# A change to a kernel

A Trainium2 kernel in raw Bass. Each change is traced through the code before it is run; then its result is given, and at the end why.

## The inputs

From the reference program:

~~~python
D_MODEL = 1024
BATCH = 1
SEQ = 512
DEPTH = 1
CHUNK = 64
Q_BLOCK = 128
EPS = 1e-6
H_A = 4
DH_A = 64
W_A = H_A * 2 * DH_A
H_B = 8
DH_B = 64
W_B = H_B * DH_B
H_I = 4
D_I = 64
TOPK_MAX = 256
N_MEM = 256
H_X = 4
DH_X = D_MODEL // H_X
N_GROUPS = 4
EXP_PER_GROUP = 8
N_EXPERTS = N_GROUPS * EXP_PER_GROUP
TOP_K_INNER = 2
D_EXPERT = 512
MOE_BLOCK = 256
IN_WIDTHS = (H_A * 2 * DH_A, H_A * 2 * DH_A, H_A * 2 * DH_A, H_B * DH_B, DH_B, DH_B, H_I * D_I, D_I, H_I)
D_IN = sum(IN_WIDTHS)
IN_SPLITS = tuple(sum(IN_WIDTHS[:i + 1]) for i in range(len(IN_WIDTHS) - 1))
kernel_name = "hybrid_diff_dsa_hiermoe_block"
_drawn_inputs = setup_inputs
def setup_inputs(seed: int = 0) -> dict:
    key = jax.random.key(seed)
    ks = jax.random.split(key, 32)
    def nrm(k, shape, scale):
        return jax.random.normal(k, shape, jnp.float32) * scale
    def gain(k, shape):
        return 1.0 + 0.02 * jax.random.normal(k, shape, jnp.float32)
    L, D = DEPTH, D_MODEL
    return {
        "x": nrm(ks[0], (BATCH, SEQ, D), 1.0),
        "mem": nrm(ks[1], (BATCH, N_MEM, D), 1.0),
        "mix_norm": gain(ks[2], (L, D)),
        "w_in": nrm(ks[3], (L, D, D_IN), D ** -0.5),
        "lam_q1": nrm(ks[4], (L, DH_A), 0.1),
        "lam_k1": nrm(ks[5], (L, DH_A), 0.1),
        "lam_q2": nrm(ks[6], (L, DH_A), 0.1),
        "lam_k2": nrm(ks[7], (L, DH_A), 0.1),
        "diff_subln": gain(ks[8], (L, 2 * DH_A)),
        "w_branch_a": nrm(ks[9], (L, W_A, D), W_A ** -0.5),
        "w_branch_b": nrm(ks[10], (L, W_B, D), W_B ** -0.5),
        "w_gate": nrm(ks[11], (L, D, 2 * D), D ** -0.5),
        "b_gate": nrm(ks[12], (L, 2 * D), 0.02),
        "w_out": nrm(ks[13], (L, D, D), D ** -0.5),
        "cross_norm": gain(ks[14], (L, D)),
        "mem_norm": gain(ks[15], (L, D)),
        "w_cq": nrm(ks[16], (L, D, D), D ** -0.5),
        "w_ckv": nrm(ks[17], (L, D, 2 * D), D ** -0.5),
        "w_co": nrm(ks[18], (L, D, D), D ** -0.5),
        "ffn_norm": gain(ks[19], (L, D)),
        "w_group": nrm(ks[20], (L, D, N_GROUPS), D ** -0.5),
        "b_group": nrm(ks[21], (L, N_GROUPS), 0.01),
        "w_router": nrm(ks[22], (L, D, N_EXPERTS), D ** -0.5),
        "b_router": nrm(ks[23], (L, N_EXPERTS), 0.01),
        "w1": nrm(ks[24], (L, N_EXPERTS, D, D_EXPERT), D ** -0.5),
        "w3": nrm(ks[25], (L, N_EXPERTS, D, D_EXPERT), D ** -0.5),
        "w2": nrm(ks[26], (L, N_EXPERTS, D_EXPERT, D), D_EXPERT ** -0.5),
        "final_norm": gain(ks[27], (D,)),
    }
def setup_inputs(seed=0):
    import zlib
    import numpy as np
    out = dict(_drawn_inputs(seed))
    spreads = {}
    factors = {'lam_q2': 2.759,
     'b_gate': 4.429,
     'cross_norm': 6.169,
     'mem_norm': 8.0,
     'b_group': 56.736,
     'b_router': 33.808,
     'final_norm': 9.706,
     'ffn_norm': 8.0}
    for name, (base, spread) in spreads.items():
        noise = np.random.default_rng([zlib.crc32(name.encode()), seed]).standard_normal(out[name].shape)
        drawn = base * np.exp(spread * noise) if base else spread * noise
        out[name] = __import__('jax').numpy.asarray(drawn.astype(out[name].dtype))
    for name, factor in factors.items():
        out[name] = (out[name] * factor).astype(out[name].dtype)
    return out
~~~

## The kernel

This version passes the check below. Parts that the changes do not touch are left out, as marked.

~~~python
import collections
import math
import concourse.bass as bass
from concourse import mybir
EPS = 1e-6
D = 1024
SEQ = 512
P = 128
KT = D // P
TT = SEQ // P
CHUNK = 64
H_A, DH_A = 4, 64
H_B, DH_B = 8, 64
# ... lines 14 to 16 left out
MT = N_MEM // P
H_X = 4
DH_X = D // H_X
# ... lines 20 to 36 left out
def build(nc, x, mem, mix_norm, w_in, lam_q1, lam_k1, lam_q2, lam_k2, diff_subln, w_branch_a, w_branch_b,
# ... lines 38 to 65 left out
    eraw = [at(f"eraw{s}", [P, 2 * WCH], f32, a) for s, a in enumerate(E_SLOTS)]
# ... lines 67 to 72 left out
    xf = at("xf", [P, TT, D], f32, R_A, 16 * KB)
    gates = at("gates", [P, 2 * KT, SEQ], f32, R_B)
    junk_raw = at("junk_raw", [P, D], f32, R_RAW, 44 * KB)
    junk_c = at("junk_c", [P, D], f32, R_C, 36 * KB)
    hn = at("hn", [P, TT, D], f32, R_B)
    qc_hi, qc_lo = (at(f"qc_{n}", [P, 2, 2, SEQ], f32r, R_B, 8 * KB * i) for i, n in enumerate(("hi", "lo")))
# ... lines 79 to 92 left out
    mrow = at("mrow", [P, MT, D], f32, R_C)
# ... lines 94 to 97 left out
    vc_hi = at("vc_hi", [P, MT, D], f32r, R_C, 32 * KB)
    vc_lo = at("vc_lo", [P, MT, D], f32r, R_RAW, 24 * KB)
    oT_hi = at("oT_hi", [P, KT, SEQ], f32r, R_C, 16 * KB)
    fT = at("fT", [P, KT, SEQ], f32, R_C, 16 * KB)
    gain_o = at("gain_o", [P, D], f32, R_C, 4 * KB)
# ... lines 103 to 112 left out
    xrow = at("xrow", [P, TT, D], f32, R_H)
    ya = at("ya", [P, TT, 512], f32, R_H)
    h = at("h", [P, TT, D], f32, R_H)
    blk = at("blk", [P, D], f32, R_C, 16 * KB)
# ... lines 117 to 121 left out
    Yh = at("Yh", [P, D], f32r, R_C)
    Yl = at("Yl", [P, D], f32r, R_C, 32 * KB)
    S = at("S", [P, SEQ], f32r, R_C, 39 * KB)
    h_hi = at("h_hi", [P, TT, D], f32r, E_SLOTS[7])
    h_lo = at("h_lo", [P, TT, D], f32r, E_SLOTS[8])
    o_rows = at("o_rows", [P, TT, D], f32, E_SLOTS[6])
# ... lines 128 to 133 left out
    spare = [at(f"spare{k}", [P, 512], f32, R_C, (28, 32, 0, 2)[k] * KB) for k in range(4)]
    slot_row = at("slot_row", [P, TOPK, SEQ], f32, R_C, 12 * KB)
    junk_t = at("junk_t", [P, D], f32, R_C, 8 * KB)
# ... lines 137 to 141 left out
    Yo = at("Yo", [BLK, D], f32, R_C, 28 * KB)
# ... lines 143 to 149 left out
    slot_i, low_i = (at(n, [P, TOPK * TT], i32, R_C, 23 * KB + 32 * i) for i, n in enumerate(("slot_i", "low_i")))
    low_f, pair_f = (at(n, [P, TOPK * TT], f32, R_C, 23 * KB + 64 + 32 * i) for i, n in enumerate(("low_f", "pair_f")))
# ... lines 152 to 185 left out
    ss = small("ss", [P, 16])
    rs = small("rs", [P, 16])
    nw = small("nw", [P, 16])
    vv = small("vv", [P, 16])
    sqr = small("sqr", [P, 16])
# ... lines 191 to 237 left out
    xrows = nc.dram_tensor("xrows", (SEQ, D), f32).ap()
    ps = [nc.alloc_psum_tensor(f"ps{b}", [P, 512], f32) for b in range(8)]
# ... lines 240 to 252 left out
        for half in (0, 1):
# ... lines 254 to 272 left out
    CH_CV = [tm_chunks(wckv, D + 512 * n) for n in (0, 1)]
# ... lines 274 to 280 left out
    for n, (_, parts) in enumerate(chunks):
# ... lines 282 to 404 left out
    steps += [("norm", "h2"), ("rank",), ("x_at",)]
    use, fills = {}, [0]
    def fill(*key):
        use[key] = (fills[0] % 8, fills[0] // 8)
# ... lines 409 to 438 left out
    bank_uses = [max([n + 1 for b, n in use.values() if b == bank] or [0]) for bank in range(8)]
    sem = nc.alloc_semaphore
# ... lines 441 to 444 left out
    spare_loaded, rows_used, gather_begun = sem("spare_loaded"), sem("rows_used"), sem("gather_begun")
# ... lines 446 to 451 left out
    n_sum, n_mean, n_root, n_out = (sem(n) for n in ("norm_sum", "norm_mean", "norm_root", "norm_out"))
# ... lines 453 to 465 left out
    comb_made, comb_added = sem("comb_made"), sem("comb_added")
    over_loaded, over_pe, over_act, over_dve = (sem(f"over_{n}") for n in ("loaded", "pe", "act", "dve"))
    xf_pooled = sem('xf_pooled')
    xf_stored, x_tab, x_found = sem("xf_stored"), sem("x_tab"), sem("x_found")
    diag_made, rows_made, gate_tab, gates_found = sem("diag_made"), sem("rows_made"), sem("gate_tab"), sem("gates_found")
    rows_spread = sem("rows_spread")
    cleared = sem("cleared")
    over_seen, over_clear, over_tab, over_chain = sem("over_seen"), sem("over_clear"), sem("over_tab"), sem("over_chain")
    over_found, over_x, over_link = sem("over_found"), sem("over_x"), sem("over_link")
    over_read = sem("over_read")
    last_loaded = [sem(f"last_loaded{i}") for i in (0, 1)]
    odd_spread, pairs_known, x_halves, x_firsts = (sem(n) for n in ("odd_spread", "pairs_known", "x_halves", "x_firsts"))
    u_half, gain_halved, out_done = (sem(n) for n in ("u_half", "gain_halved", "out_done"))
    out_scaled = [sem(f"out_scaled{t}") for t in range(TT)]
# ... lines 480 to 486 stand in the diff
        NORM_NO[name] = roots[0] + 1
        roots[0] += {"x": TT // 2, "h2": TT, "out": TT // 2}.get(name, 1)
        NORMS[name] = tiles
        OUT_UPTO[name] = sum(NORMS.values())
        SUM_UPTO[name] = sum(n for a, n in NORMS.items() if a != "ya")
    T_NO = {}
    for s in steps:
        if s[0] in ("xT", "yT", "mT", "cT") or s[0] == "av" and UNITS[s[1]][0] == "B":
            T_NO[s] = len(T_NO) + 1
    def kv(qt):
        return P * (qt + 1)
    halves = [s[1] for s in steps if s[0] == "tm" and s[3] == 0]
    def used_when(n):
        if n in halves:
# ... lines 501 to 515 left out
    SEQ_W = []
# ... lines 517 to 521 left out
    W_AT = {ec: n for n, ec in enumerate(SEQ_W)}
# ... lines 523 to 526 left out
    SPARED = SEQ_W[8]
    REFILL_ROWS = [slice(0, 1), slice(1, 2), slice(2, 4)]
    LOADS, PLACE, LAST_OF = [], {}, {}
    dmas, took = collections.Counter(), [0]
    def take(units, pieces=(None,)):
        slot, half = took[0] // 2 % NS, took[0] % 2
# ... lines 533 to 537 left out
        for i, ec in enumerate(units):
            PLACE[ec] = slot, half + i, half, 16 * dmas[slot, half]
            LAST_OF[slot, half + i] = W_AT[ec] + 1
    for e, c in SEQ_W:
        if e % 2 or c % 2:
            continue
        if (e // 2, c // 2) in HALVED:
            for unit in ((e, c), (e + 1, c), (e, c + 1), (e + 1, c + 1)):
                if unit in SEQ_W[-2:]:
                    take([unit], [slice(0, 1), slice(1, 2)])
                elif unit != SPARED:
# ... lines 549 to 554 left out
    REFILL = next(n for n, load in enumerate(LOADS) if load[-1])
# ... lines 556 to 565 left out
    LANE_BANK = [7, 3]
    LANE_AT = 8
# ... lines 568 to 573 left out
    def expert_src(e, c, n):
        v = (w1v, w3v, w2v)[c // 2]
        if c >= 4 and isinstance(e, int) and e // 2 == NPAIR - 1:
            v = w2v_last
        rows = 4 if c < 4 else 2
        k = slice(rows * (c % 2), rows * (c % 2 + n))
        if isinstance(e, int):
            return v[e, :, k]
        return v[bass.ds(e, 1), :, k].rearrange("e p k n -> (e p) k n")
    def row_tile(kk):
        return slice(kk, D, 8)
    def hidden_tile(ff, p=0):
        return slice(P * ff, P * ff + P) if p == NPAIR - 1 else slice(ff, DE, 4)
    def unit_rows(e, c, k):
        if (e, c) == SPARED:
            return spare[k][:, :]
        slot, half, _, _ = PLACE[e, c]
        return eraw[slot][:, WCH * half + 512 * k:WCH * half + 512 * k + 512]
    def place_view(slot, start, c, n):
        return eraw[slot][:, start:start + WCH * n].rearrange("p (k n) -> p k n", n=512 if c < 4 else D)
    block = nc.Block()
    with block:
        @block.sync
        def _(sp):
# ... lines 598 to 603 left out
            for i, v in enumerate((lam_q1, lam_k1, lam_q2, lam_k2)):
# ... lines 605 to 612 left out
            def load_units(n):
                slot, half, e, c, halves, rows, _ = LOADS[n]
                dst, src = place_view(slot, WCH * half, c, halves), expert_src(e, c, halves)
# ... lines 616 to 625 left out
            for s in steps:
                if s == ("norm", "h2"):
# ... lines 628 to 630 left out
                    sp.dma_start(gain_o[:, :], final_norm.partition_broadcast(P)).then_inc(gain_loaded, 16)
# ... lines 632 to 642 left out
                        load_chunk(s[1] + RING - 1)
                elif s == ("cscore", H_X - 1):
                    b, n = use["fm", CH_CQ[-1], 1]
                    sp.wait_ge(bank_full[b], n + 1)
                    load_place(0)
            for n, places in ((3, (0, 1)), (4, (2,))):
                sp.wait_ge(w_lo, [c for c in range(NCH) if c % RING in places][-1] + 1)
                load_place(n)
            sp.wait_ge(*used_when(CH_CO[1]))
            load_place(5)
            b, n = use["tm", CH_CO[1], TT - 1]
            sp.wait_ge(bank_full[b], n + 1)
            load_place(6)
            sp.wait_ge(route_exp, 1)
# ... lines 657 to 666 stand in the diff
                if n < REFILL + 4:
                    sp.wait_ge(rows_used, 2 * LOADS[n][-2].stop)
                else:
                    sp.wait_ge(e_wused, LOADS[n][-1])
                load_units(n)
            sp.wait_ge(slots_done, 1)
            n_over = sp.value_load(over_i[0:1, 0:1], min_val=0, max_val=MAX_OVER)
            for t in range(TT):
                sp.wait_ge(out_scaled[t], 1)
                sp.dma_start(out[0, P * t:P * t + P, :], o_rows[:, t, :]).then_inc(out_done, 16)
            with sp.If(n_over > 0):
                with sp.Fori(NE, n_over + NE) as i:
                    e = sp.value_load(over_i[0:1, bass.ds(i - (NE - 1), 1)], min_val=0, max_val=NE - 1)
                    sp.wait_ge(e_wused, len(SEQ_W))
                    sp.wait_ge(over_pe, i * 5 - (NE * 5 - 1))
                    for c in range(6):
                        sp.dma_start(place_view(c // 2, WCH * (c % 2), c, 1), expert_src(e, c, 1)).then_inc(over_loaded, 16)
                sp.wait_ge(out_done, 16 * TT)
                sp.wait_ge(lane_stored, 16)
                for t in range(TT):
                    sp.wait_ge(out_again, t + 1)
# ... lines 688 to 690 left out
            sp.wait_ge(lane_stored, 16)
        @block.gpsimd
        def _(pool):
            links = [0]
            def link(ins):
                links[0] += 1
                ins.then_inc(pool_chain, 1)
                pool.wait_ge(pool_chain, links[0])
# ... lines 699 to 727 left out
            def take_pair(p):
                pool.memset(blk[:, :], 0.0).then_inc(cleared, 1)
# ... lines 730 to 732 left out
                    pool.wait_ge(xf_pooled, 16)
                    pool.wait_ge(x_found, 1)
                pool.indirect_dma_start(out=blk[:, :], out_offset=None, in_=xrows,
                                        in_offset=bass.IndirectOffsetOnAxis(ap=x_at[:, p:p + 1], axis=0),
                                        bounds_check=SEQ - 1, oob_is_err=False).then_inc(blk_loaded, 16)
                if p == 0:
                    pool.memset(mark[:, :], 0.0).then_inc(gather_begun, 1)
            pool.wait_ge(onehots, 1)
            take_pair(0)
            pool.wait_ge(xt_done, 1)
            take_pair(1)
            for p in range(2, NPAIR):
                pool.wait_ge(xt_done, p)
                take_pair(p)
# ... lines 747 to 753 stand in the diff
            with pool.If(n_over > 0):
                pool.wait_ge(lane_stored, 16)
                with pool.Fori(NE, n_over + NE) as i:
                    pool.wait_ge(over_found, i - (NE - 1))
                    pool.sem_inc(over_seen, 1)
                    pool.memset(blk[0:BLK, :], 0.0).then_inc(over_clear, 1)
                    pool.wait_ge(over_clear, i - (NE - 1))
                    pool.sem_inc(over_seen, 1)
                    pool.indirect_dma_start(out=blk[0:BLK, :], out_offset=None, in_=xrows,
                                            in_offset=bass.IndirectOffsetOnAxis(ap=cur_i[:, 0:1], axis=0),
                                            bounds_check=SEQ - 1, oob_is_err=False).then_inc(over_x, 16)
        @block.scalar
        def _(act):
            def tile_of(*key):
# ... lines 768 to 775 left out
            def root(name, c, step=0):
                act.wait_ge(n_mean, NORM_NO[name] + step)
                act.activation(sqr[:, c], vv[:, c], ACT.Sqrt).then_inc(n_root, 1)
            def norm(name):
# ... lines 780 to 782 left out
                if name == "x":
                    act.wait_ge(const_done, 1)
                    act.activation(sqr[:, 15:16], ident[:, 0:1], ACT.Sqrt)
                first = SUM_UPTO[name] - NORMS[name]
                for t in range(NORMS[name]):
                    if first + t:
                        act.wait_ge(n_sum, first + t)
                    if name == "x":
                        act.wait_ge(x_loaded[t], 16)
                    act.activation(junk_raw[:, :], src[:, t, :], ACT.Square, accum_out=ss[:, t:t + 1]).then_inc(n_sum, 1)
# ... lines 793 to 801 left out
            for s in steps:
                kind = s[0]
                if kind == "cols":
# ... lines 805 to 807 left out
                    act.activation(cols[:, 40:41], p[:, 40:41], ACT.Copy, scale=1.0 - LAMBDA_INIT).then_inc(freed(*s), 1)
# ... lines 809 to 811 left out
                elif kind == "norm":
                    if s[1] != "h2":
                        norm(s[1])
                elif kind == "co":
                    t = s[1]
                    if t == 0:
                        act.activation(sqr[:, 15:16], ident[:, 0:1], ACT.Sqrt)
                        act.wait_ge(const_done, 2)
                        act.activation(odd_b[:, :, :], odd_e[:, :].unsqueeze(1).to_broadcast([P, TT, NE]), ACT.Copy,
                                       scale=0.5 / P).then_inc(odd_spread, 1)
                    act.wait_ge(n_sum, SUM_UPTO["h1"] + t)
                    copied("tm", CH_CO[1], t)
                    act.activation(junk_c[:, :], h[:, t, :], ACT.Square, accum_out=ss[:, t:t + 1]).then_inc(n_sum, 1)
                elif kind == "hv":
                    t = s[1]
                    act.wait_ge(n_mean, NORM_NO["h2"] + t)
                    act.activation(sqr[:, t:t + 1], vv[:, t:t + 1], ACT.Sqrt).then_inc(n_root, 1)
# ... lines 829 to 831 left out
                elif kind == "hx":
                    t = s[1]
                    act.wait_ge(h2_rooted, t + 1)
                    act.activation(xf[:, t, :], h[:, t, :], ACT.Copy, scale=rs[:, t:t + 1]).then_inc(n_out, 1)
                    if t != 1:
                        store_row(t)
                elif kind == "h1sum":
                    t = s[1]
                    act.wait_ge(n_sum, SUM_UPTO["h1"] - TT + t)
                    for n in CH_WO:
                        copied("tm", n, t)
                    act.activation(junk_raw[:, :], h[:, t, :], ACT.Square, accum_out=ss[:, t:t + 1]).then_inc(n_sum, 1)
# ... lines 844 to 852 left out
                elif kind in ("xT", "mT", "cT"):
# ... lines 854 to 859 left out
                    act.activation(dst[:, k, :], p[:, 0:ncol], ACT.Copy,
                                   scale=cols[:, g0 + k:g0 + k + 1]).then_inc(act_hi, 1)
                elif kind == "yT":
                    j = s[2]
                    act.activation(yaT_hi[:, j, :], tile_of(*s)[:, :], ACT.Copy, scale=cols[:, 40:41]).then_inc(act_hi, 1)
# ... lines 865 to 868 left out
                elif kind == "fm":
# ... lines 870 to 880 left out
                    elif n in CH_QA:
                        act.activation(qaT[:, 2 * CH_QA.index(n) + j, :], p[:, :], ACT.Copy,
                                       scale=DH_A ** -0.5).then_inc(freed(*s), 1)
                    elif n in CH_KA:
                        act.activation(kaT[:, 2 * CH_KA.index(n) + j, :], p[:, :], ACT.Copy).then_inc(freed(*s), 1)
                    elif n in CH_QB:
                        act.activation(qbT[:, 2 * CH_QB.index(n) + j, :], p[:, :], ACT.Copy,
                                       scale=DH_B ** -0.5).then_inc(freed(*s), 1)
# ... lines 889 to 894 left out
                    elif n in CH_CQ:
# ... lines 896 to 898 left out
                        act.activation(qc_hi[:, hx % 2, j, :], p[:, :], ACT.Copy, scale=DH_X ** -0.5).then_inc(qc_high, 1)
                elif kind == "vbwi":
                    act.activation(vbwi[:, :], tile_of(*s)[0:DH_B + H_I, :], ACT.Copy).then_inc(freed(*s), 1)
                elif kind == "vbwiT":
                    p = tile_of(*s)[:, 0:TT * 68].rearrange("p (t n) -> p t n", n=68)
                    act.activation(wi[:, :, :], p[:, :, 64:68], ACT.Copy, scale=H_I ** -0.5 * D_I ** -0.5)
# ... lines 905 to 929 left out
                elif kind == "fin" and UNITS[s[1]][0] == "B":
# ... lines 931 to 933 left out
                    for m in (0, 1):
                        b = sbuf[u % 3][m][:, 0:kv(qt)]
                        ins = act.activation(b, b, ACT.Copy, scale=rsum[:, u % 3, m:m + 1])
# ... lines 937 to 946 left out
                elif kind == "av":
                    u = s[1]
                    br, qt, j = UNITS[u]
                    if br == "A":
                        p = tile_of(*s)
                        act.activation(p[:, P:2 * P], p[:, 0:P], ACT.Square, scale=rsum[:, u % 3, 0:1],
                                       accum_out=ss[:, H_A * qt + j:H_A * qt + j + 1])
                        act.activation(ya[:, qt, P * j:P * j + P], tile_of(*s)[:, 0:P], ACT.Copy,
                                       scale=rsum[:, u % 3, 0:1]).then_inc(freed(*s), 1)
# ... lines 956 to 993 left out
            act.activation(by_p[:, :, :], one_pair[:, :, :], ACT.Copy, scale=p_col[:, 0:1])
            for t in range(TT):
                ins = act.activation(by_tile[:, t::TT, :], one_pair[:, t::TT, :], ACT.Copy, scale=float(P * t - NONE_AT))
# ... lines 997 to 999 left out
            def rows_kept(p):
# ... lines 1001 to 1007 left out
                for k in range(4):
                    ins = act.activation(XT[p % 2][:, k, :], ps[0][:, P * k:P * k + P], ACT.Copy, scale=gain_x[:, k:k + 1])
# ... lines 1010 to 1018 left out
            def last_hidden(half):
                p = NPAIR - 1
                act.wait_ge(turned, p + half + 1)
                act.wait_ge(e_wused, both_used(p - 1, 5))
                act.activation(HT[:, 2 * half:2 * half + 2, :],
                               ps[U_BANK[half]][:, 0:2 * P].rearrange("p (f n) -> p f n", n=P),
                               ACT.Copy).then_inc(ht_kept, 1)
# ... lines 1026 to 1035 left out
            act.activation(gain_o[:, :], gain_o[:, :], ACT.Copy, scale=-0.5).then_inc(gain_halved, 1)
            for p in range(NPAIR):
# ... lines 1038 to 1050 left out
                    rows_kept(p + 1)
                if p == 0:
                    for k, bank in enumerate((3, 6)):
                        act.wait_ge(rows_made, k + 1)
                        act.activation(slot_row[:, k, :], ps[bank][:, :], ACT.Copy).then_inc(rows_spread, 1)
            n_over = act.value_load(over_i[0:1, 0:1], min_val=0, max_val=MAX_OVER)
            def high_rows(n):
                c = slice(512 * n, 512 * n + 512)
                act.activation(h_hi[:, :, c], h[:, :, c], ACT.Copy).then_inc(h_high, 1)
            def squares(t):
                act.wait_ge(n_sum, SUM_UPTO["h2"] + t)
                act.activation(o_rows[:, TT - 1, :], h[:, t, :], ACT.Square, accum_out=ss[:, t:t + 1]).then_inc(n_sum, 1)
            act.activation(sqr[:, 15:16], ident[:, 0:1], ACT.Sqrt)
            act.wait_ge(comb_added, NC * (NPAIR - 1))
            act.wait_ge(e_wused, both_used(NPAIR - 2, 5))
# ... lines 1066 to 1076 stand in the diff
            for n, bank in enumerate(LANE_BANK):
                act.wait_ge(lane_made, n + 1)
                act.activation(junk_t[:, 512 * n:512 * n + 512], ps[bank][:, :], ACT.Square,
# ... lines 1080 to 1085 stand in the diff
                    for k in range(KT):
                        ins = act.activation(XTo[:, k, :], ps[7 * (k // 4)][:, BLK * (k % 4):BLK * (k % 4) + BLK],
                                             ACT.Copy, scale=gain_x[:, k:k + 1])
                    ins.then_inc(over_act, 1)
                    act.wait_ge(over_pe, i * 5 - (NE * 5 - 3))
                    act.activation(Gs_o[0:BLK, :], ps[1][0:BLK, :], ACT.Copy)
                    act.activation(Us_o[0:BLK, :], ps[2][0:BLK, :], ACT.Copy).then_inc(over_act, 1)
                    act.wait_ge(over_pe, i * 5 - (NE * 5 - 4))
                    act.activation(sg_o[:, :, :], ps[3][:, 0:4 * BLK].rearrange("p (f n) -> p f n", n=BLK),
                                   ACT.Sigmoid).then_inc(over_act, 1)
                    act.wait_ge(over_pe, i * 5 - (NE * 5 - 5))
                    for n in (0, 1):
                        ins = act.activation(Yo[:, 512 * n:512 * n + 512], ps[4 + n][0:BLK, :], ACT.Copy, scale=cur_f[:, 1:2])
                    ins.then_inc(over_act, 1)
                act.activation(sqr[:, 15:16], ident[:, 0:1], ACT.Sqrt)
                for t in range(TT):
                    act.wait_ge(comb_added, NC * (NPAIR - 1) + LAST_COMB.index((t, 1)) + 1)
                    act.wait_ge(n_sum, SUM_UPTO["h2"] + TT + t)
                    act.activation(junk_t[:, :], h[:, t, :], ACT.Square, accum_out=ss[:, t:t + 1]).then_inc(n_sum, 1)
# ... lines 1105 to 1107 left out
        def _(dve):
            links = [0]
            def link(ins):
                links[0] += 1
                ins.then_inc(dve_chain, 1)
                dve.wait_ge(dve_chain, links[0])
# ... lines 1114 to 1122 left out
            def inverse_root(name, n, c, step=0):
                v, r, w = vv[:, c], rs[:, c], nw[:, c]
                if name != "x" and step == 0:
                    dve.wait_ge(n_out, OUT_UPTO[name] - NORMS[name])
                dve.tensor_scalar(v, ss[:, c], 1.0 / n, EPS, ALU.mult, ALU.add).then_inc(n_mean, 1)
                dve.wait_ge(n_root, NORM_NO[name] + step)
                link(dve.reciprocal(r, sqr[:, c]))
# ... lines 1130 to 1133 left out
            def norm(name):
                if name == "x":
                    for step in (0, 1):
                        dve.wait_ge(n_sum, 2 * step + 2)
                        inverse_root(name, D, slice(2 * step, 2 * step + 2), step)
                        for t in (2 * step, 2 * step + 1):
                            dve.tensor_scalar(xrow[:, t, :], xrow[:, t, :], rs[:, t:t + 1], None, ALU.mult).then_inc(n_out, 1)
                    return
                dve.wait_ge(n_sum, SUM_UPTO[name])
                inverse_root(name, D, slice(0, NORMS[name]))
                for t in range(NORMS[name]):
                    r = rs[:, t:t + 1]
                    dve.tensor_scalar(mrow[:, t, :], mrow[:, t, :], r, None, ALU.mult).then_inc(n_out, 1)
            def norm_of_tile(name, t):
                dve.wait_ge(n_sum, SUM_UPTO[name] - TT + t + 1)
                inverse_root(name, D, slice(t, t + 1), t)
                dve.scalar_tensor_tensor(h[:, t, :], h[:, t, :], rs[:, t:t + 1], gain_o[:, :],
                                         ALU.mult, ALU.mult).then_inc(n_out, 1)
            for s in steps:
                kind = s[0]
                if kind == "norm" and s[1] != "h2":
# ... lines 1155 to 1165 left out
                elif kind == "h1root":
                    dve.wait_ge(n_sum, SUM_UPTO["h1"])
                    inverse_root("h1", D, slice(0, TT))
                elif kind == "h1scale":
                    t = s[1]
                    dve.tensor_scalar(hn[:, t, :], h[:, t, :], rs[:, t:t + 1], None, ALU.mult).then_inc(n_out, 1)
# ... lines 1172 to 1225 left out
                elif kind == "fin":
# ... lines 1227 to 1231 left out
                    if br == "A":
                        link(dve.reciprocal(rsum[:, u % 3, 0:2], ssum[:, u % 3, 0:2]))
# ... lines 1234 to 1237 left out
                    else:
                        dve.reciprocal(rsum[:, u % 3, 0:2], ssum[:, u % 3, 0:2]).then_inc(sum_inverted, 1)
# ... lines 1240 to 1247 left out
                elif kind == "yanorm":
# ... lines 1249 to 1251 left out
                    dve.tensor_tensor(y, y, rs[:, 0:16].unsqueeze(2).to_broadcast([P, 16, P]), ALU.mult).then_inc(n_out, 1)
# ... lines 1253 to 1283 left out
                elif kind == "hv":
# ... lines 1285 to 1287 left out
                    dve.wait_ge(n_sum, SUM_UPTO["h2"] - TT + t + 1)
                    dve.tensor_scalar(vv[:, t:t + 1], ss[:, t:t + 1], 1.0 / D, EPS, ALU.mult, ALU.add).then_inc(n_mean, 1)
# ... lines 1290 to 1292 left out
                elif kind == "hc":
                    t = s[1]
                    r, w = rs[:, t:t + 1], nw[:, t:t + 1]
                    dve.wait_ge(n_mean, NORM_NO["h2"] + t)
                    dve.wait_ge(n_root, NORM_NO["h2"] + t)
                    link(dve.reciprocal(r, sqr[:, t:t + 1]))
                    link(dve.tensor_tensor(w, r, r, ALU.mult))
                    link(dve.tensor_tensor(w, w, vv[:, t:t + 1], ALU.mult))
# ... lines 1301 to 1342 left out
                elif kind == "cfin":
# ... lines 1344 to 1346 left out
                    link(dve.reciprocal(rsum[:, hx % 2, 0:TT], ssum[:, hx % 2, 0:TT]))
# ... lines 1348 to 1357 left out
            for half, ts in enumerate((range(TT - 1), [TT - 1])):
                p = tile_of("logits", half)
                for t in ts:
                    ins = dve.scalar_tensor_tensor(r_log[:, t, :], p[:, (NG + NE) * t:(NG + NE) * (t + 1)], rs[:, t:t + 1],
# ... lines 1362 to 1417 left out
            link(dve.reciprocal(g12[:, 0, :], r_gsum))
# ... lines 1419 to 1481 left out
            def add_one(no, t, n, bank):
                dve.wait_ge(comb_made, no + 1)
                if no >= NC:
                    dve.wait_ge(comb_added, no + 1 - NC // 2)
                v = h[:, t, 512 * n:512 * n + 512]
                dve.tensor_tensor(v, ps[bank][:, :], v, ALU.add).then_inc(comb_added, 1)
            def add_half(p, half):
                for j in range(NC // 2 * half, NC // 2 * (half + 1)):
                    add_one(NC * p + j, *COMB[j], comb_bank(p, j))
            def lane_tokens():
                link(dve.tensor_copy(lane_tok[:, :], x_at[:, NPAIR - 1:NPAIR]))
                dve.tensor_scalar(lane_diag[:, :], ident[:, :], lane_tok[:, 0:1], None, ALU.mult).then_inc(lane_spread, 1)
                link(dve.tensor_scalar(tok_at[:, :], tile_col[:, 0:TT], p_col[:, 0:1], float(NONE_AT), ALU.add, ALU.add))
            def lane_tables():
                dve.wait_ge(lane_row, 1)
                tokens = ps[LANE_BANK[0]][:, 0:P]
# ... lines 1498 to 1503 stand in the diff
                dve.tensor_tensor(h_lo[:, :, c], h[:, :, c], h_hi[:, :, c].bitcast(f32), ALU.subtract).then_inc(h_low, 1)
            def body(p):
                if p == NPAIR - 1:
                    dve.wait_ge(e_wused, both_used(p - 1, 3))
                    lane_tokens()
                    rest(p - 1)
                    add_half(p - 1, 0)
                dve.wait_ge(sg_done, p + 1)
                dve.tensor_tensor(gg[:, :], ps[1][:, :], sg[:, :], ALU.mult).then_inc(gg_done, 1)
                if 0 < p < NPAIR - 1:
                    rest(p - 1)
                if p + 1 < NPAIR:
                    rows_kept(p + 1)
                if 0 < p < NPAIR - 1:
                    add_half(p - 1, 0)
                if p and p != NPAIR - 2:
                    add_half(p - 1, 1)
                if p == NPAIR - 1:
                    lane_tables()
                dve.wait_ge(gg_done, p + 1)
                if p:
                    dve.wait_ge(turned, p)
                else:
                    dve.wait_ge(rows_made, TOPK)
                if p < NPAIR - 1:
                    dve.wait_ge(e_wused, both_used(p, 3))
# ... lines 1530 to 1541 stand in the diff
                if p == NPAIR - 2:
                    add_half(p - 1, 1)
                if p < NPAIR - 1:
                    owned(p)
            rows_kept(0)
            rest_of_tables()
            dve.wait_ge(gates_found, 1)
            dve.tensor_copy(pair_gates[:, :], ps[GATE_BANK][:, 0:NE // 2])
            link(dve.tensor_copy(lane_col[:, :], ps[GATE_BANK][:, NE // 2:NE // 2 + 1]))
            link(dve.tensor_scalar(pair_slots[:, :], pairs[:, 0:NE // 2], lane_col[:, 0:1], None, ALU.add))
            for p in range(NPAIR):
# ... lines 1553 to 1599 stand in the diff
                def far_link(ins):
                    far_links[0] += 1
                    ins.then_inc(over_chain, 1)
                    dve.wait_ge(over_chain, far_links[0])
                dve.wait_ge(comb_added, NC * (NPAIR - 1))
                far_link(dve.memset(count_o[:, :], -1.0))
                far_link(dve.tensor_scalar(c_o[:, :], lane_col[0:BLK, :], float(BLK * NE - BLK), None, ALU.add))
                wide = [P, TOPK * TT, NOQ]
                far_link(dve.tensor_copy(slot_i[:, :], slot_f[:, :]))
                far_link(dve.tensor_scalar(low_i[:, :], slot_i[:, :], 2 * BLK - 1, None, ALU.bitwise_and))
                far_link(dve.tensor_copy(low_f[:, :], low_i[:, :]))
                far_link(dve.tensor_tensor(pair_f[:, :], slot_f[:, :], low_f[:, :], ALU.subtract))
                far_link(dve.tensor_tensor(far_pair[:, :, :], pairs[:, NE // 2:].unsqueeze(1).to_broadcast(wide),
                                           pair_f[:, :].unsqueeze(2).to_broadcast(wide), ALU.is_equal))
                pair_hots(far_pair, [(far_p, None), (far_tile, tile_col)] + list(zip(far_gate, gate_part)))
# ... lines 1615 to 1618 left out
                with dve.Fori(NE, n_over + NE) as i:
# ... lines 1620 to 1639 left out
                    for (t, n), bank in zip(LAST_COMB, LAST_BANK):
                        v = h[:, t, 512 * n:512 * n + 512]
                        ins = dve.tensor_tensor(v, ps[bank][:, :], v, ALU.add)
# ... lines 1643 to 1646 left out
                for step in (0, 1):
                    mean(step, TT)
                    dve.wait_ge(n_mean, NORM_NO["out"] + 2 + step)
                    dve.wait_ge(n_root, NORM_NO["out"] + 2 + step)
                    r, w, v, q = (a[:, 2 * step:2 * step + 2] for a in (rs, nw, vv, sqr))
                    far_link(dve.reciprocal(r, q))
# ... lines 1653 to 1655 left out
                    for t in (2 * step, 2 * step + 1):
                        dve.scalar_tensor_tensor(h[:, t, :], h[:, t, :], rs[:, t:t + 1], gain_o[:, :],
                                                 ALU.mult, ALU.mult).then_inc(out_again, 1)
        @block.tensor
        def _(pe):
# ... lines 1661 to 1683 left out
            def stay_awake(n):
                for _ in range(n):
                    pe.matmul(ps[IDLE_BANK][:, 0:256], ident[:, :], gain_o[:, 0:256], start=True, stop=True)
            for s in steps:
# ... lines 1688 to 1777 left out
                elif kind == "tm":
# ... lines 1779 to 1789 left out
                    tiles = MT if what[:2] == "vc" else TT
                    passes = [(range(tiles), range(4))]
                    if what == "co0":
                        passes = [(range(tiles), (0, 1)), (range(tiles), (2, 3))] if half else [(range(tiles - 1), range(4))]
# ... lines 1794 to 1968 left out
            def transpose_rows(p):
# ... lines 1970 to 1972 left out
                for k in range(KT):
                    ins = pe.transpose(ps[7 * (k // 4)][:, P * (k % 4):P * (k % 4) + P], blk[:, row_tile(k)], ident[:, :])
# ... lines 1975 to 1977 left out
            def loaded(p, c):
                for e in (2 * p, 2 * p + 1):
                    if (e, c) == SPARED:
                        pe.wait_ge(spare_loaded, 64)
                    else:
                        slot, _, first, upto = PLACE[e, c]
                        pe.wait_ge(e_loaded[slot][first], upto)
# ... lines 1985 to 2042 left out
                        ins = pe.matmul(ps[4 + n][rows, :], HT[:, ff, rows], unit_rows(2 * p + m, c, 2 * f + n),
                                        start=(ff == 0), stop=(ff == 3))
                        if (n, ff, m) == (0, 3, 1):
                            ins.then_inc(y_half, 1)
                        if (n, f) == (1, 1):
                            ins.then_inc(e_wused, 1)
            def combine(t, n, bank):
                o = ps[bank][:, :]
                c = slice(512 * n, 512 * n + 512)
                pe.matmul(o, S[:, P * t:P * t + P], Yh[:, c], start=True, stop=False)
                pe.matmul(o, S[:, P * t:P * t + P], Yl[:, c], start=False, stop=True).then_inc(comb_made, 1)
            def combine_half(p, half):
                pe.wait_ge(s_done, 2 * p + 2)
                pe.wait_ge(yl_kept, 2 * p + 2)
                for j in range(NC // 2 * half, NC // 2 * (half + 1)):
# ... lines 2058 to 2068 stand in the diff
                if p == NPAIR - 1:
                    pe.wait_ge(xt_kept, 2 * p + 1)
                    turn_hidden(p - 1)
                    down(p - 1, 4)
                    down(p - 1, 5)
                    pe.wait_ge(comb_added, NC * (p - 1))
                    up(p, 0)
                    combine_half(p - 1, 0)
                    up(p, 1)
                    pe.wait_ge(lane_spread, 1)
                    pe.matmul(ps[LANE_BANK[0]][:, 0:P], ones_f[:, :], lane_diag[:, :], start=True, stop=True).then_inc(lane_row, 1)
                    combine_half(p - 1, 1)
                    last_up(2)
                    last_up(3)
                    turn_last(0)
                    own_rows(0)
# ... lines 2085 to 2095 left out
                else:
# ... lines 2097 to 2103 left out
                    for k, bank in enumerate((3, 6)):
                        pe.wait_ge(diag_made, k + 1)
                        pe.matmul(ps[bank][:, :], ones_f[:, :], diag[k][:, :, :], start=True, stop=True).then_inc(rows_made, 1)
# ... lines 2107 to 2117 left out
                up(p, 3, (0, 1))
                combine_half(p - 1, 1)
                up(p, 3, (2, 3))
            for b in range(8):
                if bank_uses[b] and b != use["x_at",][0]:
                    pe.wait_ge(bank_free[b], bank_uses[b])
            pe.wait_ge(x_found, 1)
            pe.wait_ge(gate_tab, 1)
            o = ps[GATE_BANK]
            pair_table(o[:, 0:NE // 2], one_lane, slice(0, P), by_gate)
            pe.matmul(o[:, NE // 2:NE // 2 + 1], lane[:, :], ident[:, 0:1], start=True, stop=True).then_inc(gates_found, 1)
            stay_awake(2)
            transpose_rows(0)
            for p in range(NPAIR):
                body(p)
# ... lines 2133 to 2146 stand in the diff
                    for half in (0, 1):
                        c = NOQ * (2 * k + half)
                        ins = pair_table(ps[0][0:BLK, c:c + NOQ], lane_o, slice(BLK * half, BLK * half + BLK), v)
                ins.then_inc(over_tab, 1)
                with pe.Fori(NE, n_over + NE) as i:
                    pe.wait_ge(over_loaded, i * 96 - (NE * 96 - 96))
                    pe.wait_ge(over_x, i * 16 - (NE * 16 - 16))
                    for k in range(KT):
                        ins = pe.matmul(ps[7 * (k // 4)][:, BLK * (k % 4):BLK * (k % 4) + BLK], blk[0:BLK, row_tile(k)],
                                        ident[0:BLK, 0:BLK], start=True, stop=True)
                    ins.then_inc(over_pe, 1)
                    pe.wait_ge(over_act, i * 4 - (NE * 4 - 1))
                    for m in (0, 1):
                        for k in range(KT):
                            ins = pe.matmul(ps[1 + m][0:BLK, :], XTo[:, k, :], eraw[m][:, 512 * k:512 * k + 512],
# ... lines 2162 to 2164 left out
                    for src, bank in ((Gs_o, 3), (Us_o, 6)):
                        for f in range(4):
                            ins = pe.matmul(ps[bank][:, BLK * f:BLK * f + BLK], src[0:BLK, hidden_tile(f)],
# ... lines 2168 to 2170 left out
                    for ff in range(4):
                        for n in (0, 1):
                            ins = pe.matmul(ps[4 + n][0:BLK, :], HTo[:, ff, :],
                                            eraw[2][:, D * ff + 512 * n:D * ff + 512 * n + 512],
# ... lines 2175 to 2178 left out
                    for (t, n), bank in zip(LAST_COMB, LAST_BANK):
                        ins = pe.matmul(ps[bank][:, :], S_o[:, P * t:P * t + P], Yo[:, 512 * n:512 * n + 512],
# ... lines 2181 to 2186 left out
                for j, (t, n) in enumerate(LAST_COMB):
# ... lines 2188 to 2192 left out
def kernel(**inputs):
# ... lines 2194 to 2202 left out
    out = nc.dram_tensor("out", (1, SEQ, D), mybir.dt.float32, kind="ExternalOutput").ap()
    build(nc, out=out, **args)
    return run_bass_kernel_spmd(nc, [arrays], core_ids=[0]).results[0]["out"]
~~~

## The check

Each version is built for the chip and then run in the instruction-level simulator with its race detector on. The run must end, and the outputs must be finite and agree with the reference within bounds. A version can fail by a data race, a semaphore race, a deadlock, NaN or inf, wrong values, a read of memory that it has not written, or a refusal by the build. The simulator fills memory that was never written with NaN and refuses most reads of bytes that still belong to an earlier tile.

## Change 1, to the kernel above

~~~diff
--- before.py
+++ after.py
@@ -480,7 +480,7 @@
     h_high, h_low = sem("h_high"), sem("h_low")
     lane_spread, lane_row, lanes_known = sem("lane_spread"), sem("lane_row"), sem("lanes_known")
     lane_made, lane_sum, lane_mean, lane_root = (sem(f"lane_{n}") for n in ("made", "sum", "mean", "root"))
-    lane_scaled, lane_stored, out_again = sem("lane_scaled"), sem("lane_stored"), sem("out_again")
+    lane_rooted, lane_scaled, lane_stored, out_again = (sem(n) for n in ("lane_rooted", "lane_scaled", "lane_stored", "out_again"))
     NORMS, SUM_UPTO, OUT_UPTO, NORM_NO = {}, {}, {}, {}
     roots = [0]
     for name, tiles in (("x", TT), ("ya", 1), ("mem", MT), ("h1", TT), ("h2", TT), ("out", TT)):
@@ -657,10 +657,12 @@
             load_place(7)
             b, n = use["logits", 1]
             sp.wait_ge(bank_full[b], n + 1)
+            for k in (0, 1):
+                sp.dma_start(spare[k][:, :], expert_src(*SPARED, 1)[:, k]).then_inc(spare_loaded, 16)
             sp.wait_ge(xf_stored, 16 * (TT - 1))
             sp.wait_ge(xf_pooled, 16)
             sp.wait_ge(gather_begun, 1)
-            for k in range(4):
+            for k in (2, 3):
                 sp.dma_start(spare[k][:, :], expert_src(*SPARED, 1)[:, k]).then_inc(spare_loaded, 16)
             load_place(NS - 1)
             for n in range(REFILL, len(LOADS)):
@@ -747,7 +749,7 @@
             pool.wait_ge(slots_done, 1)
             n_over = pool.value_load(over_i[0:1, 0:1], min_val=0, max_val=MAX_OVER)
             pool.wait_ge(out_done, 16 * TT)
-            pool.wait_ge(lane_scaled, 1)
+            pool.wait_ge(lane_scaled, 2)
             pool.indirect_dma_start(out=out[0], out_offset=bass.IndirectOffsetOnAxis(ap=x_at[:, NPAIR - 1:NPAIR], axis=0),
                                     in_=blk[:, :], in_offset=None,
                                     bounds_check=SEQ - 1, oob_is_err=False).then_inc(lane_stored, 16)
@@ -1066,11 +1068,11 @@
             high_rows(0)
             squares(0)
             squares(1)
-            last_hidden(0)
-            last_hidden(1)
             root("out", slice(0, 2), 0)
             high_rows(1)
+            last_hidden(0)
             squares(2)
+            last_hidden(1)
             squares(3)
             root("out", slice(2, 4), 1)
             output(NPAIR - 1)
@@ -1080,6 +1082,8 @@
                                accum_out=ss[:, LANE_AT + n:LANE_AT + n + 1]).then_inc(lane_sum, 1)
             act.wait_ge(lane_mean, 1)
             act.activation(sqr[:, LANE_AT:LANE_AT + 1], vv[:, LANE_AT:LANE_AT + 1], ACT.Sqrt).then_inc(lane_root, 1)
+            act.wait_ge(lane_rooted, 1)
+            act.activation(blk[:, 0:512], blk[:, 0:512], ACT.Copy, scale=rs[:, LANE_AT:LANE_AT + 1]).then_inc(lane_scaled, 1)
             with act.If(n_over > 0):
                 with act.Fori(NE, n_over + NE) as i:
                     act.wait_ge(over_pe, i * 5 - (NE * 5 - 2))
@@ -1498,6 +1502,19 @@
                 for t in range(TT):
                     dve.tensor_scalar(St[:, t, :], tokens, tok_at[:, t:t + 1], None, ALU.is_equal)
                 dve.tensor_scalar(twin[:, :], tokens, lane_tok[:, 0:1], None, ALU.is_equal).then_inc(lanes_known, 1)
+            def mean(step, first=0):
+                c = slice(2 * step, 2 * step + 2)
+                dve.wait_ge(n_sum, SUM_UPTO["h2"] + first + 2 * step + 2)
+                dve.tensor_scalar(vv[:, c], ss[:, c], 1.0 / D, EPS, ALU.mult, ALU.add).then_inc(n_mean, 1)
+            def minus_two_roots(step):
+                c = slice(2 * step, 2 * step + 2)
+                r, w = rs[:, c], nw[:, c]
+                dve.wait_ge(n_mean, NORM_NO["out"] + step)
+                dve.wait_ge(n_root, NORM_NO["out"] + step)
+                link(dve.reciprocal(r, sqr[:, c]))
+                link(dve.tensor_tensor(w, r, r, ALU.mult))
+                link(dve.tensor_tensor(w, w, vv[:, c], ALU.mult))
+                link(dve.scalar_tensor_tensor(r, w, -3.0, r, ALU.add, ALU.mult))
             def low_rows(n):
                 dve.wait_ge(h_high, n + 1)
                 c = slice(512 * n, 512 * n + 512)
@@ -1530,12 +1547,14 @@
                     dve.scalar_tensor_tensor(Hs[:, :], gg[:, :], pair_gates[:, p:p + 1], ps[2][:, :],
                                              ALU.mult, ALU.mult).then_inc(h_done, 1)
                 else:
+                    low_rows(0)
                     for half, bank in enumerate(U_BANK):
                         c = slice(DE // 2 * half, DE // 2 * half + DE // 2)
                         if half == 0:
                             dve.wait_ge(u_half, 1)
                         else:
-                            low_rows(0)
+                            mean(0)
+                            minus_two_roots(0)
                             dve.wait_ge(e_wused, both_used(p, 3))
                         dve.scalar_tensor_tensor(Hs[:, c], gg[:, c], pair_gates[:, p:p + 1], ps[bank][:, 0:DE // 2],
                                                  ALU.mult, ALU.mult).then_inc(h_done, 1)
@@ -1553,47 +1572,38 @@
                 if p == NPAIR - 1:
                     n_over = dve.value_load(over_i[0:1, 0:1], min_val=0, max_val=MAX_OVER)
                 body(p)
-            def mean(step, first=0):
-                c = slice(2 * step, 2 * step + 2)
-                dve.wait_ge(n_sum, SUM_UPTO["h2"] + first + 2 * step + 2)
-                dve.tensor_scalar(vv[:, c], ss[:, c], 1.0 / D, EPS, ALU.mult, ALU.add).then_inc(n_mean, 1)
-            def roots_of(c):
-                r, w = rs[:, c], nw[:, c]
-                link(dve.reciprocal(r, sqr[:, c]))
-                link(dve.tensor_tensor(w, r, r, ALU.mult))
-                link(dve.tensor_tensor(w, w, vv[:, c], ALU.mult))
-                link(dve.scalar_tensor_tensor(r, w, -3.0, r, ALU.add, ALU.mult))
-            def minus_two_roots(step, first=0):
-                dve.wait_ge(n_mean, NORM_NO["out"] + first + step)
-                dve.wait_ge(n_root, NORM_NO["out"] + first + step)
-                roots_of(slice(2 * step, 2 * step + 2))
             def scaled(t):
                 dve.scalar_tensor_tensor(o_rows[:, t, :], h[:, t, :], rs[:, t:t + 1], gain_o[:, :],
                                          ALU.mult, ALU.mult).then_inc(out_scaled[t], 1)
-            mean(0)
             dve.wait_ge(gain_halved, 1)
-            minus_two_roots(0)
             scaled(0)
             scaled(1)
             low_rows(1)
             mean(1)
             minus_two_roots(1)
             scaled(2)
+            scaled(3)
             rest(NPAIR - 1)
-            scaled(3)
+            def gained(n):
+                half = slice(512 * n, 512 * n + 512)
+                dve.tensor_tensor(blk[:, half], ps[LANE_BANK[n]][:, :], gain_o[:, half], ALU.mult)
             c = slice(LANE_AT, LANE_AT + 1)
             dve.wait_ge(lane_sum, 1)
             link(dve.tensor_scalar(vv[:, c], ss[:, c], 1.0 / D, EPS, ALU.mult, ALU.add))
+            gained(0)
             dve.wait_ge(lane_sum, 2)
             dve.scalar_tensor_tensor(vv[:, c], ss[:, LANE_AT + 1:LANE_AT + 2], 1.0 / D, vv[:, c],
                                      ALU.mult, ALU.add).then_inc(lane_mean, 1)
+            gained(1)
             dve.wait_ge(lane_mean, 1)
             dve.wait_ge(lane_root, 1)
-            roots_of(c)
-            for n, bank in enumerate(LANE_BANK):
-                half = slice(512 * n, 512 * n + 512)
-                ins = dve.scalar_tensor_tensor(blk[:, half], ps[bank][:, :], rs[:, c], gain_o[:, half], ALU.mult, ALU.mult)
-            ins.then_inc(lane_scaled, 1)
+            r, w = rs[:, c], nw[:, c]
+            link(dve.reciprocal(r, sqr[:, c]))
+            link(dve.tensor_tensor(w, r, r, ALU.mult))
+            link(dve.tensor_tensor(w, w, vv[:, c], ALU.mult))
+            dve.scalar_tensor_tensor(r, w, -3.0, r, ALU.add, ALU.mult).then_inc(lane_rooted, 1)
+            dve.wait_ge(lane_rooted, 1)
+            dve.tensor_scalar(blk[:, 512:1024], blk[:, 512:1024], rs[:, c], None, ALU.mult).then_inc(lane_scaled, 1)
             with dve.If(n_over > 0):
                 owned(NPAIR - 1)
                 far_links = [0]
@@ -2058,11 +2068,11 @@
                     if half and comb_bank(p, j) == COMB_BANK[j]:
                         pe.wait_ge(comb_added, NC * p + j - NC // 2 + 1)
                     combine(*COMB[j], comb_bank(p, j))
-            def own_rows(n):
+            def own_rows(n, tiles=range(TT)):
                 c = slice(512 * n, 512 * n + 512)
                 pe.wait_ge(lanes_known, 1)
                 pe.wait_ge(h_low, n + 1)
-                for t in range(TT):
+                for t in tiles:
                     for part in (h_hi, h_lo):
                         pe.matmul(ps[LANE_BANK[n]][:, :], St[:, t, :], part[:, t, c], start=(t == 0 and part is h_hi), stop=False)
             def body(p):
@@ -2133,14 +2143,14 @@
             n_over = pe.value_load(over_i[0:1, 0:1], min_val=0, max_val=MAX_OVER)
             down(NPAIR - 1, 4)
             down(NPAIR - 1, 5)
-            own_rows(1)
             for n, bank in enumerate(LANE_BANK):
+                own_rows(1, (2 * n, 2 * n + 1))
                 pe.wait_ge(yl_kept, 2 * (NPAIR - 1) + n + 1)
                 c = slice(512 * n, 512 * n + 512)
                 pe.matmul(ps[bank][:, :], twin[:, :], Yh[:, c], start=False, stop=False)
                 pe.matmul(ps[bank][:, :], twin[:, :], Yl[:, c], start=False, stop=True).then_inc(lane_made, 1)
             with pe.If(n_over > 0):
-                pe.wait_ge(lane_scaled, 1)
+                pe.wait_ge(lane_scaled, 2)
                 pe.sem_inc(over_pe, 1)
                 pe.wait_ge(over_tab, 1)
                 for k, v in enumerate(((far_p, far_tile), far_gate)):
~~~

### Trace

1. The hunks, in order.
- H1: new semaphore `lane_rooted`.
- H2 (sync): the loads of `spare[0]`, `spare[1]` move above the waits on `xf_stored`, `xf_pooled`, `gather_begun`; `spare[2]`, `spare[3]` stay below. Semaphore `spare_loaded`.
- H3 (pool): the scatter of `blk` waits for `lane_scaled >= 2`.
- H4 (act): `root("out", 0:2)` moves before `last_hidden(0)`; `last_hidden` calls are interleaved with `squares(2)`, `squares(3)`.
- H5 (act): new in-place scale of `blk[:, 0:512]` by `rs[:, 8:9]` after `lane_rooted`; increments `lane_scaled`.
- H6 (dve): `mean`, `minus_two_roots` defined earlier; `roots_of` inlined.
- H7 (dve): in the last pair `low_rows(0)` moves before half 0; `mean(0)`, `minus_two_roots(0)` move before half 1.
- H8 (dve): `scaled(3)` before `rest`; `gained(n)` writes `blk` halves from `ps[7]`, `ps[3]`; the final scale is split between dve (512:1024) and act (0:512).
- H9 (pe): `own_rows` takes `tiles`.
- H10 (pe): `own_rows(1)` is split into tiles (0,1) and (2,3) around the bank 7 matmuls; the overflow branch waits for `lane_scaled >= 2`.

2. H2, bytes. `spare[0]` is R_C 28–30 KB, `spare[1]` is 32–34 KB, `spare[2]` 0–2 KB, `spare[3]` 2–4 KB. Earlier tenants of 28–34 KB in the printed lines: `fT` and `oT_hi` (16–32 KB), `vc_hi` (32–40 KB). `junk_c` starts at 36 KB, `blk` ends at 20 KB, `xf` is in R_A. Is an earlier tenant still live? The loads follow `sp.wait_ge(bank_full[b], n + 1)` for `use["logits", 1]`, and before it the waits on `CH_CO[1]` and `route_exp`. Matmuls complete in program order (the Trainium skill, "TensorE: Matmul & The Clock Gate"), so TensorE reads issued before that fill are done. The readers of `fT` are left out. `Yl` (32–36 KB) is a later tenant; `spare_loaded` still totals 4 × 16 = 64, the value in `pe.wait_ge(spare_loaded, 64)`. The printed lines show no conflict.

3. H4 and H7, cycle check. Dve, last pair: `low_rows(0)` needs `h_high >= 1` from `high_rows(0)`, which act issues after `comb_added >= NC * (NPAIR - 1)`. The `add_half(p - 1, 1)` that supplies it stands earlier in dve's `body`. `mean(0)` needs `n_sum >= SUM_UPTO["h2"] + 2`, given by `squares(0)`, `squares(1)`, both before `root`. `root` waits on `n_mean`, given by `mean(0)`; `minus_two_roots(0)` waits on `n_root`, given by `root`. Act reaches `root` before `last_hidden(0)`, so dve's delayed half 1 `h_done` feeds `last_hidden(1)` without a loop. `last_hidden(0)` needs `turn_last(0)`, which stands before `own_rows(0)` on pe. `squares(2)` waits for `n_sum >= SUM_UPTO["h2"] + 2`, already met. No cycle forms among the printed waits.

4. H7 and H8, `o_rows[:, 3]`. `squares(t)` uses `o_rows[:, TT - 1, :]` as junk. `scaled(3)` follows `mean(1)`, whose wait is `n_sum >= SUM_UPTO["h2"] + 4`, so all four junk writes have finished. `scaled(0)` reads `rs[:, 0:1]` after the last `link` of `minus_two_roots(0)` and reads `gain_o` after `gain_halved`. Both orders hold.

5. H10, accumulation in bank 3 (`LANE_BANK[1]`). Trip n = 0: t = 0 with `h_hi` has `start=True` on `ps[3]`, then t = 1; then the twin matmuls go to `ps[7]` with `start=False`, `lane_made` = 1. Trip n = 1: t = 2, 3 add onto `ps[3]`, then twin, `lane_made` = 2. The start clears only bank 3, and nothing restarts it in between. The sums match the old ones.

6. H8, PSUM readers. Act squares `ps[7]` after `lane_made >= 1` and increments `lane_sum` to 1. `gained(0)` reads `ps[7]` after `dve.wait_ge(lane_sum, 1)`; act is then on `ps[3]`. `gained(1)` reads `ps[3]` after `dve.wait_ge(lane_sum, 2)`. Each bank has one engine at a time, and each `tensor_tensor` has one PSUM input. The pe wait `lane_scaled >= 2` needs dve's increment, which follows `lane_rooted`, later than both reads. Closed.

7. H5, act's read of `blk[:, 0:512]`. `gained(0)` carries no increment, but `link(dve.reciprocal(...))` comes after it and dve waits on that link before the instruction that raises `lane_rooted`. Act waits on `lane_rooted >= 1`, and the same increment sits on the writer of `rs[:, 8:9]`. Dve's own scale of `blk[:, 512:1024]` follows `gained(1)` behind three links and `dve.wait_ge(lane_rooted, 1)`. `lane_scaled` gets one increment from each engine, and both waiters ask for 2, the full count. Values: the old `ps * rs * gain_o` becomes `(ps * gain_o) * rs`, equal up to rounding.

8. H8, the lane variance. Dve's sequence is now:
 a. `link(dve.tensor_scalar(vv[:, c], ss[:, 8], ...))`, waited on;
 b. `gained(0)`;
 c. `scalar_tensor_tensor(vv[:, c], ss[:, 9], 1/D, vv[:, c])`, raising `lane_mean`;
 d. `gained(1)`, then waits on `lane_mean` and `lane_root`.
Step c reads `vv[:, 8]` after the link in a. The reciprocal reads `sqr[:, 8]` after `lane_root`. Every read has its wait.

9. H8, earlier users of `blk`. `gained(0)` writes `blk` earlier than the old code, after `lane_sum >= 1` rather than after `lane_root`. The last reader is `transpose_rows(NPAIR - 1)` on pe, which precedes the matmul raising `lane_made`, and `lane_made` precedes `lane_sum`. The gather into `blk` finished before those transposes. `slot_row` (12 KB onward) and `slot_i` are not touched by this reorder; `junk_t` is 8–12 KB, outside `blk`.

10. H7, `low_rows(0)` earlier. It writes `h_lo[:, :, 0:512]` in `E_SLOTS[8]`. Before, it followed `dve.wait_ge(u_half, 1)`; now it stands ahead of that wait and follows `h_high >= 1`. Act raised that after `e_wused >= both_used(NPAIR - 2, 5)`, so all weights of the previous pair are consumed. Which units of the last pair sit in slot 8 is decided in lines left out; the old position was already ahead of `both_used(p, 3)` and of `down(NPAIR - 1, ·)`. Only units read up to `u_half` could differ, and dve has waited on `sg_done` and `gg_done` for this pair by then.

11. H8, `rest(NPAIR - 1)` after `scaled(3)`. It gives `yl_kept` later. Act's `output(NPAIR - 1)` follows `root(…, 1)`, which needs only `mean(1)`. Pe's `down(NPAIR - 1, 4)` needs `ht_kept`, from `last_hidden`; `own_rows(1, …)` needs `h_low >= 2` from `low_rows(1)`, issued before `mean(1)`. `mean(1)` needs `squares(3)`, behind `last_hidden(1)`, which needs dve's half 1, already issued. All are met.

12. Weighing. No step reached a fault in the printed lines. The riskiest new access is the pair of early loads into R_C 28–34 KB; the line that closes it is `sp.wait_ge(bank_full[b], n + 1)` for `use["logits", 1]`, and the choice of 28 and 32 KB leaves the 0–4 KB pair behind the gather waits. Next is act's read of `blk[:, 0:512]`, closed by `act.wait_ge(lane_rooted, 1)`. The residual risk is a data race on bytes whose users are left out. The forecast is a pass.

Verdict before the run: it passes the check (chance of passing: 66 in 100).

### Result

The version passed the check.

## Why change 1 passed

A near version failed with a data race:

~~~text
PsumBankConflict: PSUM bank conflict (core 0): Activation READ(ps7) and the earlier DVE READ(ps7) both use PSUM bank 7, partitions 0-31, and nothing orders them: the earlier instruction is DVE instruction #902 and engine Activation is only synchronized with DVE instructions through #900.
Prior Instruction I-4321 : DVE TensorTensor wait:S[lane_made]>=1 out=[dt.float32@blk_113_set:[[1024, 128], [1, 512]]] in=[dt.float32@ps7_set:[[512, 128], [1, 512]], dt.float32@gain_o_101_set:[[1024, 128], [1, 512]]] op=AluOpType.mult 
[cut]
~~~

From that version to this one:

~~~diff
--- before.py
+++ after.py
@@ -1587,14 +1587,13 @@
             def gained(n):
                 half = slice(512 * n, 512 * n + 512)
-                dve.wait_ge(lane_made, n + 1)
                 dve.tensor_tensor(blk[:, half], ps[LANE_BANK[n]][:, :], gain_o[:, half], ALU.mult)
             c = slice(LANE_AT, LANE_AT + 1)
-            gained(0)
             dve.wait_ge(lane_sum, 1)
             link(dve.tensor_scalar(vv[:, c], ss[:, c], 1.0 / D, EPS, ALU.mult, ALU.add))
-            gained(1)
+            gained(0)
             dve.wait_ge(lane_sum, 2)
             dve.scalar_tensor_tensor(vv[:, c], ss[:, LANE_AT + 1:LANE_AT + 2], 1.0 / D, vv[:, c],
                                      ALU.mult, ALU.add).then_inc(lane_mean, 1)
+            gained(1)
             dve.wait_ge(lane_mean, 1)
             dve.wait_ge(lane_root, 1)
~~~

The tightest place is the pair of readers of the lane banks. Act squares `ps[7]` and `ps[3]` after `lane_made`, and the change moves dve's read of the same banks earlier, into `gained(n)`. The Trainium skill, "PSUM — Partial Sum Buffer", states the rule: two engines on one bank and quadrant at once collide, read against read included, with an error and wrong data for the readers.

Here `gained(0)` stands after `dve.wait_ge(lane_sum, 1)` and `gained(1)` after `dve.wait_ge(lane_sum, 2)`. Each `lane_sum` increment sits on act's Square of that bank, so act has finished with the bank before dve starts. While dve reads `ps[7]`, act can only be on `ps[3]`.

The near version had `dve.wait_ge(lane_made, n + 1)` inside `gained` and called `gained(0)` before the `lane_sum` wait. That orders dve behind the matmul, but act is released by the same count, so nothing orders the two readers. The message names the dve side: I-4321, a TensorTensor with `wait:S[lane_made]>=1`, reading `ps7` and `gain_o` into `blk`. The Activation line is cut from the message; in the printed code the act read of `ps7` that `lane_made >= 1` releases is the Square into `junk_t`. The near `gained(1)` preceded `lane_sum >= 2` and was exposed the same way on bank 3, though the printed message names only bank 7. The pass settles nothing about the chip.

The trace in hindsight. Step 6 decided it: it tied each `gained(n)` to its `lane_sum` wait and found one engine per bank. Step 12 did not rank this place among the riskiest, naming the early `spare` loads and act's read of `blk[:, 0:512]` instead.

Steps 2 (readers of `fT`, timing of `Yl` against `spare[1]`), 9 (the last reader of `blk`) and 10 (which units sit in `E_SLOTS[8]`) rested on left-out lines. The run settles these for the simulator: no race was reported on those bytes, and the reordered waits of steps 3 and 11 did not deadlock.

To carry over. When a change moves a VectorE read of a PSUM bank earlier and ScalarE also reads that bank, check that one reader waits for the other's completion, directly or through another engine's waits. A wait on the matmul's semaphore releases both readers together.
